# Two transformer layers: stick-breaking attention with FFN, latent attention with routed experts

A Trainium2 kernel in raw Bass, and a series of changes to it. Each change is traced through the code, then its result is given.

The sync engine streams weight units into seven `raw` slots; the scalar engine rounds each into a `hi` slot, the vector engine subtracts to form `lo`, and the tensor engine forms each weight product from three matmuls of these parts. After two attention layers and a dense FFN, a router picks two experts per token and builds a table of `items`: eight experts, plus second blocks for experts with more than 128 tokens. For each item the engines gather tokens by a `onehot` matmul, run seven chunks of gate, up and down products through `sl`, `hb` and `hTh`/`hTl`, copy the sum to `ysb`, and scatter it back into `x`. All order between engines comes from counting semaphores, four of which (`ysb_ready`, `eh_ready`, `ehT_ready`, `back_added`) start at one through a `nop`.

## The inputs

The reference program's inputs, by name, type and shape:

~~~text
x: float32 [1, 256, 1024]
g_mix: float32 [2, 1024]
g_ffn: float32 [2, 1024]
sb_w_qkv: float32 [1, 1024, 3072]
sb_w_o: float32 [1, 1024, 1024]
kv_g_src: float32 [1024]
kv_w_a: float32 [1024, 288]
kv_g_a: float32 [256]
kv_w_b: float32 [256, 2048]
kv_g_k_nope: float32 [64]
kv_g_k_pe: float32 [32]
mla_w_q_a: float32 [1, 1024, 384]
mla_g_q_a: float32 [1, 384]
mla_w_q_b: float32 [1, 384, 1536]
mla_g_q_nope: float32 [1, 64]
mla_g_q_pe: float32 [1, 32]
mla_w_o: float32 [1, 1024, 1024]
ffn_w_gate: float32 [1, 1024, 2816]
ffn_w_up: float32 [1, 1024, 2816]
ffn_w_down: float32 [1, 2816, 1024]
moe_w_router: float32 [1, 1024, 8]
moe_b_router: float32 [1, 8]
moe_w_gate: float32 [1, 8, 1024, 3584]
moe_w_up: float32 [1, 8, 1024, 3584]
moe_w_down: float32 [1, 8, 3584, 1024]
~~~

## The kernel

This version passes the check below. Parts that the changes do not touch are left out, as marked.

~~~python
from contextlib import ExitStack
import concourse.bass as bass
from concourse import mybir
ALL = slice(None)
F32 = mybir.dt.float32
F32R = mybir.dt.float32r
I32 = mybir.dt.int32
U32 = mybir.dt.uint32
ALU = mybir.AluOpType
ACT = mybir.ActivationFunctionType
AXX = mybir.AxisListType.X
P = 128
D = 1024
S = 256
T = S // P
KD = D // P
HEADS = 16
HD = 64
ROPE = 32
QK = HD + ROPE
RQ = 384
RKV = 256
FD = 2816
FT = FD // P
FE = 3584
NE = 8
CH = 512
NC = FE // CH
EPS = 1e-6
FAR = 4096.0
OVER = S * 2 // (P + 1)
ITEMS = NE + OVER
NEG = -1e30
UNIT = 2048
RAW, HI, LO = 7, 3, 3
G_MIX0, G_FFN0, G_KV, G_MIX1, G_FFN1, G_KVA, G_QA, G_KN, G_QN = 0, 8, 16, 24, 32, 40, 42, 45, 46
NG = 47
def shape_unit(tile, n, *dims):
    names = "abcd"[:len(dims)]
    return tile[:, 0:n].rearrange(f"p ({' '.join(names)}) -> p {' '.join(names)}", **dict(zip(names, dims)))
def plan(w):
    out = []
    def rows(src, r0, n, c0, c1):
        return src[r0 * P:(r0 + n) * P, c0:c1].rearrange("(k p) n -> p k n", p=P)
# ... lines 45 to 68 left out
def expert_plan():
    out = []
    for c in range(NC):
        out += [("gate", c, 0), ("gate", c, 1), ("up", c, 0), ("up", c, 1)]
        if c:
            out += [("down", c - 1, 0), ("down", c - 1, 1)]
    return out + [("down", NC - 1, 0), ("down", NC - 1, 1)]
def build(nc, x_d, gains_d, gpe_d, rope_d, gffn1_d, wr_d, br_d, w, eg, eu, ed, out_d):
    pre = plan(w)
    NPRE = len(pre)
# ... lines 79 to 82 left out
    NI = len(item_units)
    assert NI % RAW == 0 and NI % HI == 0 and NI % LO == 0
    with ExitStack() as ctx:
# ... lines 86 to 88 left out
        def put(name, shape, dt=F32, off=None):
            n = 4
            for s in shape[1:]:
                n *= s
            n = (n + 31) // 32 * 32
            o = at[0] if off is None else off
            if off is None:
                at[0] += n
            assert o + n <= end, (name, o + n - end)
            return nc.alloc_sbuf_tensor_at(name, shape, dt, offset=o)
        def sem(name):
            return ctx.enter_context(nc.semaphore(name))
# ... lines 101 to 126 left out
        def lay(*items):
            o, got = arena, []
            for name, shape, dt in items:
                got.append(put(name, shape, dt, off=o))
                n = 4
                for s in shape[1:]:
                    n *= s
                o += (n + 31) // 32 * 32
            return got
# ... lines 136 to 141 left out
            ("kf", [P, T, HEADS, QK], F32), ("q2", [P, T, HEADS, QK], F32), ("v2", [P, T, HEADS, HD], F32),
            ("kT2", [P, HEADS, S], F32), ("qT2", [P, HEADS, S], F32))
        o = arena + 4 * (2 * T * HEADS * QK + T * HEADS * HD + HEADS * S)
        kva, qa = put("kva", [P, T, RKV + ROPE], off=o), put("qa", [P, T, RQ], off=o + 2304)
        cTh, cTl = put("cTh", [P, 2, S], F32R, off=o + 5376), put("cTl", [P, 2, S], F32R, off=o + 7424)
        aTh, aTl = put("aTh", [P, 3, S], F32R, off=o + 9472), put("aTl", [P, 3, S], F32R, off=o + 12544)
        o = arena + 4 * (2 * T * HEADS * QK + T * HEADS * HD)
        ra, rb = put("ra", [P, HEADS, ROPE], off=o), put("rb", [P, HEADS, ROPE], off=o + 2048)
        s16, r16, i16 = (put(n, [P, 4, HEADS], off=o + 4096 + 256 * k) for k, n in enumerate(("s16", "r16", "i16")))
        mask, pm, pt, mx, nm, sm, rc = lay(
            ("mask", [P, 384], F32), ("pm", [P, 4, 384], F32), ("pt", [P, 4, 384], F32),
            ("mx", [P, HEADS, 2], F32), ("nm", [P, HEADS, 2], F32), ("sm", [P, HEADS, 2], F32), ("rc", [P, HEADS, 2], F32))
        (gbc, iota, onehot, ST, xgh, xgl, sl, hb, hTh, hTl, ysb, lg, mv, mi, ix, is1, is2, msk, gte, pex, ged,
         posm, cnt, rank, sel, slot, gt, ef, junk, tab) = lay(
            ("gbc", [P, D], F32), ("iota", [P, P], F32), ("onehot", [P, T, P], F32), ("ST", [P, S], F32),
            ("xgh", [P, KD, P], F32R), ("xgl", [P, KD, P], F32R), ("sl", [P, 2, CH], F32), ("hb", [P, 2, CH], F32),
            ("hTh", [P, 2, CH], F32R), ("hTl", [P, 2, CH], F32R), ("ysb", [P, D], F32),
            ("lg", [P, T, NE], F32), ("mv", [P, T, 8], F32), ("mi", [P, T, 8], U32), ("ix", [P, T, 8], F32),
            ("is1", [P, T, NE], F32), ("is2", [P, T, NE], F32), ("msk", [P, T, NE], F32), ("gte", [P, T, NE], F32),
            ("pex", [P, T], F32), ("ged", [P, T, 4], F32), ("posm", [P, T, NE], F32), ("cnt", [P, NE], F32),
            ("rank", [P, NE + 1], F32), ("sel", [P, OVER, NE], F32), ("slot", [P, T, ITEMS], F32),
            ("gt", [P, T, ITEMS], F32), ("ef", [P, 8], F32), ("junk", [P, NE], F32), ("tab", [P, 8], I32))
        ps = ctx.enter_context(nc.psum_tensor("ps", [P, 8, CH], F32))
        raw_landed = [sem(f"raw_landed{i}") for i in range(RAW)]
        hi_ready, lo_ready, units_used = sem("hi_ready"), sem("lo_ready"), sem("units_used")
        consts_in, x_in, ones_set, consts_ready = sem("consts_in"), sem("x_in"), sem("ones_set"), sem("consts_ready")
        dve_done, act_done, pool_done = sem("dve_done"), sem("act_done"), sem("pool_done")
        sumsq_ready, rms_ready, xs_ready = sem("sumsq_ready"), sem("rms_ready"), sem("xs_ready")
        xT_raw, xTh_ready, xT_ready = sem("xT_raw"), sem("xTh_ready"), sem("xT_ready")
        qkv_out = sem("qkv_out")
        z_ready, lnp_ready, sp_ready = sem("z_ready"), sem("lnp_ready"), sem("sp_ready")
        spm_ready, expo_ready, att_exp, att_ready = sem("spm_ready"), sem("expo_ready"), sem("att_exp"), sem("att_ready")
        oT_raw, oTh_ready, oT_ready = sem("oT_raw"), sem("oTh_ready"), sem("oT_ready")
        x_added = sem("x_added")
        silu_ready, h_ready, fTh_ready, fT_ready = (sem("silu_ready"), sem("h_ready"),
                                                              sem("fTh_ready"), sem("fT_ready"))
        low_out, low_scaled, lowT_raw, lowTh_ready, lowT_ready = (
            sem("low_out"), sem("low_scaled"), sem("lowT_raw"), sem("lowTh_ready"), sem("lowT_ready"))
        kvb_out, qb_out = sem("kvb_out"), sem("qb_out")
        kq_normed, kqT_raw, qT_out, kT_out = sem("kq_normed"), sem("kqT_raw"), sem("qT_out"), sem("kT_out")
        sc_ready, max_ready, p_exp, p_ready = sem("sc_ready"), sem("max_ready"), sem("p_exp"), sem("p_ready")
        pT_raw, pT_ready, mask_ready = sem("pT_raw"), sem("pT_ready"), sem("mask_ready")
        logits_ready, wr_ready, gap_ready, gexp_ready = sem("logits_ready"), sem("wr_ready"), sem("gap_ready"), sem("gexp_ready")
        msk_ready, pos_ready, route_ready, gbc_in, iota_ready = (
            sem("msk_ready"), sem("pos_ready"), sem("route_ready"), sem("gbc_in"), sem("iota_ready"))
        onehot_ready, gath_ready, xgh_ready, xg_ready, ST_raw, ST_ready = (
            sem("onehot_ready"), sem("gath_ready"), sem("xgh_ready"), sem("xg_ready"), sem("ST_raw"), sem("ST_ready"))
        esilu_ready, eh_ready, ehT_raw, ehTh_ready, ehT_ready = (
            sem("esilu_ready"), sem("eh_ready"), sem("ehT_raw"), sem("ehTh_ready"), sem("ehT_ready"))
        ysb_ready, back_ready, back_added, out_done = (
            sem("ysb_ready"), sem("back_ready"), sem("back_added"), sem("out_done"))
        def size(dims):
            n = 1
            for s in dims:
                n *= s
            return n
        def unit_floats(i):
            return size(pre[i][1])
        def halves(u, kind=None):
            dims = pre[u][1] if kind is None else ((2, D) if kind == "down" else (4, CH))
            return [shape_unit(r[u % len(r)], size(dims), *dims) for r in (hi, lo)]
        norm_after = {1: first["sbo"] + 4, 2: first["down"], 3: first["kva"] + 2, 4: NPRE}
        class Units:
            def __init__(self, one_unit):
                self.n, self.one_unit = 0, one_unit
            def until(self, n):
                while self.n < min(n, NPRE):
                    self.one_unit(self.n, self.n, unit_floats(self.n))
                    self.n += 1
        block = ctx.enter_context(nc.Block())
        @block.sync
        def _(sp):
            for u, (_, dims, src) in enumerate(pre):
                if u >= RAW:
                    sp.wait_ge(lo_ready, u - RAW + 1)
                dst = shape_unit(raw[u % RAW], size(dims), *dims)
                if isinstance(src, list):
                    for m, part in enumerate(src):
                        sp.dma_start(dst[:, :, m, :], part).then_inc(raw_landed[u % RAW], 16)
                else:
                    sp.dma_start(dst, src).then_inc(raw_landed[u % RAW], 16)
            def load_item(j, e):
                for i, (kind, c, q) in enumerate(item_units):
                    s = (NPRE + i) % RAW
                    sp.wait_ge(lo_ready, j * NI + (NPRE + i - RAW + 1))
                    if kind == "down":
                        r0 = c * CH + q * 2 * P
                        sp.dma_start(shape_unit(raw[s], UNIT, 2, D),
                                     ed[e, r0:r0 + 2 * P, :].rearrange("(p k) n -> p k n", k=2)
                                     ).then_inc(raw_landed[s], 16)
                    else:
                        src = eg if kind == "gate" else eu
                        sp.dma_start(shape_unit(raw[s], UNIT, 4, CH),
                                     src[e, q * 4 * P:(q + 1) * 4 * P, c * CH:(c + 1) * CH].rearrange(
                                         "(k p) n -> p k n", p=P)).then_inc(raw_landed[s], 16)
            with sp.Fori(0, NE) as j:
                load_item(j, j)
            sp.wait_ge(route_ready, 1)
            over = sp.value_load(tab[0:1, 1:2], min_val=0, max_val=OVER)
            with sp.If(over > 0):
                with sp.Fori(0, over) as r:
                    e = sp.value_load(tab[0:1, bass.ds(r + 2, 1)], min_val=0, max_val=NE - 1)
                    load_item(r + NE, e)
            sp.wait_ge(back_added, over * 4 + (4 * NE + 1))
            for t in range(T):
                sp.dma_start(out_d[t * P:(t + 1) * P, :], x[:, t, :]).then_inc(out_done, 16)
            sp.wait_ge(out_done, 16 * T)
        def landed(eng, u, j=None):
            s = u % RAW
            tails = sum(pre[v][0] == "tail" for v in range(s, min(u + 1, NPRE), RAW))
            uses = 16 * (u // RAW + 1 + tails)
            eng.wait_ge(raw_landed[s], uses if j is None else j * (16 * NI // RAW) + uses)
        @block.scalar
        def _(act):
            act.dma_start(x[:], x_d.rearrange("(t p) d -> p t d", p=P)).then_inc(x_in, 16)
            for dst, src in ((gains[:], gains_d), (gpe[:], gpe_d), (rope[:], rope_d.rearrange("(t p) a r -> p t a r", p=P)),
                             (wr[:], wr_d.rearrange("(k p) e -> p k e", p=P)), (br[:], br_d.partition_broadcast(P))):
                act.dma_start(dst, src).then_inc(consts_in, 16)
            def round_unit(u, n, floats, j=None):
                landed(act, n, j)
                if j is None and u >= HI:
                    act.wait_ge(units_used, u - HI + 1)
                elif j is not None:
                    act.wait_ge(units_used, j * NI + (n - HI + 1))
                act.activation(hi[n % HI][:, 0:floats], raw[n % RAW][:, 0:floats], ACT.Copy).then_inc(hi_ready, 1)
            units = Units(round_unit)
            def root(k, cols):
                act.wait_ge(sumsq_ready, k)
                act.activation(rt[:, 0:cols], ss[:, 0:cols], ACT.Sqrt, bias=eps[:]).then_inc(rms_ready, 1)
            def norm_transposed(n, g):
                for b in range(4):
                    act.wait_ge(xT_raw, 4 * n + b + 1)
                    if n:
                        act.wait_ge(units_used, norm_after[n])
                    for k in (2 * b, 2 * b + 1):
                        got = act.activation(xTh[:, k, :], ps[:, 4 + b, (k % 2) * S:(k % 2 + 1) * S], ACT.Copy,
                                             scale=gains[:, g + k:g + k + 1])
                    got.then_inc(xTh_ready, 1)
# ... lines 280 to 293 left out
            def log_part(h):
                act.wait_ge(z_ready, h + 1)
                act.activation(ab[:, h % 4, :], ps[:, h % 4, 0:384], ACT.Abs).then_inc(act_done, 1)
                act.wait_ge(act_done, 2 * h + 1)
                act.activation(ln_[:, h % 4, :], ab[:, h % 4, :], ACT.Exp, scale=-1.0).then_inc(act_done, 1)
                act.wait_ge(act_done, 2 * h + 2)
                act.activation(ln_[:, h % 4, :], ln_[:, h % 4, :], ACT.Ln, bias=one[:]).then_inc(lnp_ready, 1)
            def att_part(h):
                act.wait_ge(expo_ready, h + 1)
                act.activation(att[:, h % 4, :], ps[:, h % 4, 0:384], ACT.Exp).then_inc(att_exp, 1)
            def head_out(layer, p):
                act.wait_ge(oT_raw, 8 * layer + p + 1)
                act.activation(xTh[:, p, :], ps[:, 4 + p % 2, 0:S], ACT.Copy).then_inc(oTh_ready, 1)
# ... lines 307 to 369 left out
            act.activation(r16[:, 0:4, :], s16[:, 0:4, :], ACT.Sqrt, bias=eps[:]).then_inc(rms_ready, 1)
            for g in range(8):
                act.wait_ge(kqT_raw, 2 * g + 1)
                act.activation(qT2[0:QK, 2 * g:2 * g + 2, :], ps[0:QK, (2 * g) % 8, :].rearrange("p (h s) -> p h s", h=2),
                               ACT.Copy, scale=gains[0:QK, G_QN:G_QN + 1]).then_inc(qT_out, 1)
            scale = float(QK) ** -0.5
            def p_part(h):
                act.wait_ge(max_ready, h + 1)
                act.activation(pm[:, h % 4, 0:P], pm[:, h % 4, 0:P], ACT.Exp, scale=scale, bias=nm[:, h, 0:1],
                               accum_out=sm[:, h, 0:1]).then_inc(p_exp, 1)
                act.activation(pm[:, h % 4, P:384], pm[:, h % 4, P:384], ACT.Exp, scale=scale, bias=nm[:, h, 1:2],
                               accum_out=sm[:, h, 1:2]).then_inc(p_exp, 1)
            def pt_part(h):
                act.wait_ge(pT_raw, h + 1)
                act.activation(pt[:, h % 4, :], ps[:, 6 + h % 2, 0:384], ACT.Copy).then_inc(pT_ready, 1)
            for i in range(HEADS + 4):
                if i < HEADS:
                    p_part(i)
                if 2 <= i < HEADS + 2:
                    pt_part(i - 2)
                if i >= 5 and i % 2 == 1:
                    head_out(1, (i - 5) // 2)
            units.until(NPRE)
            root(8, T)
            act.dma_start(gbc[:], gffn1_d.partition_broadcast(P)).then_inc(gbc_in, 16)
            norm_transposed(4, G_FFN1)
            act.wait_ge(gap_ready, 1)
            act.activation(pex[:], ged[:, :, 0], ACT.Exp).then_inc(gexp_ready, 1)
            act.wait_ge(route_ready, 1)
            items = act.value_load(tab[0:1, 0:1], min_val=NE, max_val=ITEMS)
            act.nop().then_inc(ysb_ready, 1)
            with act.Fori(0, items) as j:
                done = [0]
                def item_until(n):
                    while done[0] < n:
                        round_unit(None, NPRE + done[0], UNIT, j)
                        done[0] += 1
                item_until(3)
                act.wait_ge(gath_ready, j + 1)
                act.activation(xgh[:], ps[:, 6:8, :].rearrange("p b (k s) -> p (b k) s", s=P), ACT.Copy).then_inc(xgh_ready, 1)
                def h_hi(c):
                    act.wait_ge(ehT_raw, j * NC + (c + 1))
                    act.activation(hTh[:, c % 2, :], ps[:, 6, :], ACT.Copy).then_inc(ehTh_ready, 1)
                for c in range(NC):
                    if c:
                        item_until(6 * c + 3)
                        h_hi(c - 1)
                    item_until(6 * c + 5 if c else 7)
                    act.wait_ge(units_used, j * NI + (NPRE + (6 * c + 2 if c else 4)))
                    act.wait_ge(eh_ready, j * NC + max(c, 1))
                    act.activation(sl[:, c % 2, :], ps[:, 2 * (c % 2), :], ACT.Silu).then_inc(esilu_ready, 1)
                item_until(NI)
                h_hi(NC - 1)
                act.wait_ge(units_used, j * NI + (NPRE + NI))
                act.activation(ysb[:], ps[:, 4:6, :].rearrange("p b n -> p (b n)"), ACT.Copy).then_inc(ysb_ready, 1)
        @block.vector
        def _(dve):
            steps = [0]
            def after(ins):
                steps[0] += 1
                ins.then_inc(dve_done, 1)
                dve.wait_ge(dve_done, steps[0])
            def subtract_unit(u, n, floats, j=None):
                dve.wait_ge(hi_ready, n + 1 if j is None else j * NI + (n + 1))
                dve.tensor_tensor(lo[n % LO][:, 0:floats], raw[n % RAW][:, 0:floats],
                                  hi[n % HI][:, 0:floats].bitcast(F32), ALU.subtract).then_inc(lo_ready, 1)
            units = Units(subtract_unit)
            def reciprocal_root(k, cols):
                dve.wait_ge(rms_ready, k)
                after(dve.reciprocal(rs[:, 0:cols], rt[:, 0:cols]))
            def normalise(k):
                for t in range(T):
                    got = dve.tensor_tensor_reduce(xs[:, t, :], x[:, t, :], x[:, t, :], 1.0 / D, 0.0, ALU.mult, ALU.add,
                                                   ss[:, t:t + 1])
                got.then_inc(sumsq_ready, 1)
                reciprocal_root(k, T)
                for t in range(T):
                    dve.tensor_scalar(xs[:, t, :], x[:, t, :], rs[:, t:t + 1], None, ALU.mult).then_inc(xs_ready, 1)
            def norm_transposed(n, g):
                for b in range(4):
                    dve.wait_ge(xTh_ready, 4 * n + b + 1)
                    for k in (2 * b, 2 * b + 1):
                        got = dve.scalar_tensor_tensor(
                            out=xTl[:, k, :], in0=ps[:, 4 + b, (k % 2) * S:(k % 2 + 1) * S], scalar=gains[:, g + k:g + k + 1],
                            in1=xTh[:, k, :].bitcast(F32), op0=ALU.mult, op1=ALU.subtract)
                    got.then_inc(xT_ready, 1)
            def add_projection(n, name, count):
                dve.wait_ge(units_used, first[name] + count)
                dve.tensor_tensor(x[:].rearrange("p t d -> p (t d)"), x[:].rearrange("p t d -> p (t d)"),
                                  ps[:, 0:4, :].rearrange("p b n -> p (b n)"), ALU.add).then_inc(x_added, 1)
                dve.wait_ge(x_added, n + 1)
# ... lines 461 to 471 left out
            def softplus_part(h):
                dve.wait_ge(lnp_ready, h + 1)
                dve.scalar_tensor_tensor(out=spb[:, h % 4, :], in0=ps[:, h % 4, 0:384], scalar=0.0, in1=ln_[:, h % 4, :],
                                         op0=ALU.max, op1=ALU.add).then_inc(sp_ready, 1)
            def head_out(layer, p):
                dve.wait_ge(oTh_ready, 8 * layer + p + 1)
                dve.tensor_tensor(xTl[:, p, :], ps[:, 4 + p % 2, 0:S], xTh[:, p, :].bitcast(F32),
                                  ALU.subtract).then_inc(oT_ready, 1)
# ... lines 480 to 518 left out
            def rotate(dst, src, other, t, heads):
                cos = rope[:, t, 0, :].unsqueeze(1).to_broadcast([P, heads, ROPE])
                sin = rope[:, t, 1, :].unsqueeze(1).to_broadcast([P, heads, ROPE])
                half = ROPE // 2
                dve.tensor_tensor(other[:, :, 0:half], src[:, :, half:ROPE], sin[:, :, 0:half], ALU.mult)
                after(dve.tensor_tensor(other[:, :, half:ROPE], src[:, :, 0:half], sin[:, :, half:ROPE], ALU.mult))
                after(dve.tensor_tensor(src, src, cos, ALU.mult))
                after(dve.tensor_tensor(dst, src, other, ALU.add))
# ... lines 527 to 542 left out
            def head_squares(src, dim, row):
                tmp = sq[:, 0:HEADS * dim].rearrange("p (h d) -> p h d", d=dim)
                after(dve.scalar_tensor_tensor(out=tmp, in0=src, scalar=1.0 / dim, in1=src, op0=ALU.mult, op1=ALU.mult))
                after(dve.tensor_reduce(s16[:, row, :], tmp, AXX, ALU.add))
# ... lines 547 to 568 left out
            def head_scale(src, dim, row):
                return dve.tensor_tensor(src, src, i16[:, row, :].unsqueeze(2).to_broadcast([P, HEADS, dim]), ALU.mult)
# ... lines 571 to 592 left out
            def max_part(h):
                dve.wait_ge(sc_ready, h + 1)
                after(dve.tensor_tensor(pm[:, h % 4, :], ps[:, h % 4, 0:384], mask[:], ALU.add))
                dve.tensor_reduce(mx[:, h, 0:1], pm[:, h % 4, 0:P], AXX, ALU.max)
                after(dve.tensor_reduce(mx[:, h, 1:2], pm[:, h % 4, P:384], AXX, ALU.max))
                dve.tensor_scalar(nm[:, h, :], mx[:, h, :], -float(QK) ** -0.5, None, ALU.mult).then_inc(max_ready, 1)
            def share_part(h):
                dve.wait_ge(p_exp, 2 * h + 2)
                after(dve.reciprocal(rc[:, h, :], sm[:, h, :]))
                dve.tensor_scalar(pm[:, h % 4, 0:P], pm[:, h % 4, 0:P], rc[:, h, 0:1], None, ALU.mult).then_inc(p_ready, 1)
                dve.tensor_scalar(pm[:, h % 4, P:384], pm[:, h % 4, P:384], rc[:, h, 1:2], None,
                                  ALU.mult).then_inc(p_ready, 1)
# ... lines 605 to 623 left out
            for t in range(T):
                after(dve.max(mv[:, t, :], lg[:, t, :]))
                after(dve.max_index(mi[:, t, :], mv[:, t, :], lg[:, t, :]))
            dve.tensor_tensor(ged[:, :, 0], mv[:, :, 1], mv[:, :, 0], ALU.subtract).then_inc(gap_ready, 1)
# ... lines 628 to 637 left out
                after(dve.tensor_scalar(gte[:, t, :], is1[:, t, :], ged[:, t, 2:3], None, ALU.mult))
                after(dve.scalar_tensor_tensor(out=gte[:, t, :], in0=is2[:, t, :], scalar=ged[:, t, 3:4], in1=gte[:, t, :],
                                               op0=ALU.mult, op1=ALU.add))
            dve.wait_ge(pos_ready, 1)
            for t in range(T):
                after(dve.scalar_tensor_tensor(out=posm[:, t, :], in0=msk[:, t, :], scalar=-FAR,
                                               in1=ps[:, 1, t * NE:(t + 1) * NE], op0=ALU.mult, op1=ALU.add))
                after(dve.tensor_scalar(posm[:, t, :], posm[:, t, :], FAR, None, ALU.add))
            after(dve.tensor_scalar(cnt[:], ps[:, 1, 2 * NE:3 * NE], float(P), None, ALU.is_gt))
            after(dve.memset(rank[:], 0.0))
            for e in range(NE):
                after(dve.tensor_tensor(rank[:, e + 1:e + 2], rank[:, e:e + 1], cnt[:, e:e + 1], ALU.add))
            for r in range(OVER):
                after(dve.scalar_tensor_tensor(out=sel[:, r, :], in0=rank[:, 0:NE], scalar=float(r), in1=cnt[:],
                                               op0=ALU.is_equal, op1=ALU.mult))
            after(dve.tensor_copy(slot[:, :, 0:NE], posm[:]))
            after(dve.tensor_copy(gt[:, :, 0:NE], gte[:]))
            for r in range(OVER):
                for t in range(T):
                    after(dve.tensor_tensor_reduce(junk[:], posm[:, t, :], sel[:, r, :], 1.0, -float(P), ALU.mult, ALU.add,
                                                   slot[:, t, NE + r:NE + r + 1]))
                    after(dve.tensor_tensor_reduce(junk[:], gte[:, t, :], sel[:, r, :], 1.0, 0.0, ALU.mult, ALU.add,
                                                   gt[:, t, NE + r:NE + r + 1]))
                after(dve.tensor_tensor_reduce(junk[:], iota8[:], sel[:, r, :], 1.0, 0.0, ALU.mult, ALU.add,
                                               ef[:, 2 + r:3 + r]))
            after(dve.tensor_copy(ef[:, 1:2], rank[:, NE:NE + 1]))
            after(dve.tensor_scalar(ef[:, 0:1], rank[:, NE:NE + 1], float(NE), None, ALU.add))
            dve.tensor_copy(tab[:, 0:2 + OVER], ef[:, 0:2 + OVER]).then_inc(route_ready, 1)
            dve.wait_ge(route_ready, 1)
            items = dve.value_load(tab[0:1, 0:1], min_val=NE, max_val=ITEMS)
            for counts_from_one in (eh_ready, ehT_ready, back_added):
                dve.nop().then_inc(counts_from_one, 1)
            with dve.Fori(0, items) as j:
                for t in range(T):
                    got = dve.tensor_scalar(onehot[:, t, :], iota[:], slot[:, t, bass.ds(j, 1)], None, ALU.is_equal)
                got.then_inc(onehot_ready, 1)
                done = [0]
                def item_until(n):
                    while done[0] < n:
                        subtract_unit(None, NPRE + done[0], UNIT, j)
                        done[0] += 1
                item_until(3)
                dve.wait_ge(xgh_ready, j + 1)
                dve.tensor_tensor(xgl[:], ps[:, 6:8, :].rearrange("p b (k s) -> p (b k) s", s=P), xgh[:].bitcast(F32),
                                  ALU.subtract).then_inc(xg_ready, 1)
                dve.wait_ge(ST_raw, j + 1)
                dve.tensor_copy(ST[:], ps[:, 4, 0:S]).then_inc(ST_ready, 1)
                def h_lo(c):
                    dve.wait_ge(ehTh_ready, j * NC + (c + 1))
                    dve.tensor_tensor(hTl[:, c % 2, :], ps[:, 6, :], hTh[:, c % 2, :].bitcast(F32),
                                      ALU.subtract).then_inc(ehT_ready, 1)
                for c in range(NC):
                    if c:
                        item_until(6 * c + 3)
                        h_lo(c - 1)
                    item_until(6 * c + 5 if c else 7)
                    dve.wait_ge(esilu_ready, j * NC + (c + 1))
                    dve.tensor_tensor(hb[:, c % 2, :], sl[:, c % 2, :], ps[:, 2 * (c % 2) + 1, :], ALU.mult).then_inc(eh_ready, 1)
                item_until(NI)
                h_lo(NC - 1)
                for n in range(4):
                    t, half = n // 2, n % 2
                    dve.wait_ge(back_ready, j * 4 + (n + 1))
                    xo = x[:, t, half * CH:(half + 1) * CH]
                    dve.scalar_tensor_tensor(out=xo, in0=ps[:, 6 + n % 2, :], scalar=gt[:, t, bass.ds(j, 1)], in1=xo,
                                             op0=ALU.mult, op1=ALU.add).then_inc(back_added, 1)
        @block.gpsimd
        def _(pool):
# ... lines 706 to 715 left out
            def diagonal(tile):
                v = tile.rearrange("p (b n) -> p b n", b=3)[:, 0:3:2, :]
                return pool.affine_select(out=v, in_=v, compare_op=ALU.is_gt, fill=0.0, base=0,
                                          pattern=[[0, 2], [1, P]], channel_multiplier=-1)
            for i in range(HEADS + 2):
                if i < HEADS:
                    pool.wait_ge(sp_ready, i + 1)
                    diagonal(spb[:, i % 4, :]).then_inc(spm_ready, 1)
                if i >= 2:
# ... lines 725 to 736 left out
        def _(pe):
            def three(out, a, b, start, stop):
                pe.matmul(out, a[0], b[0], start=start, stop=False, skip_group_check=True)
                pe.matmul(out, a[0], b[1], start=False, stop=False, skip_group_check=True)
                return pe.matmul(out, a[1], b[0], start=False, stop=stop, skip_group_check=True)
            def both(h, l, *at):
                return h[at], l[at]
            def transpose_x(n):
                pe.wait_ge(xs_ready, 2 * (n if n < 3 else n - 1) + 2)
                for b in range(4):
                    for k in (2 * b, 2 * b + 1):
                        for t in range(T):
                            o = (k % 2) * S + t * P
                            got = pe.transpose(ps[:, 4 + b, o:o + P], xs[:, t, k * P:(k + 1) * P], ident[:])
                    got.then_inc(xT_raw, 1)
            def split(u):
                pe.wait_ge(lo_ready, u + 1)
                return halves(u)
# ... lines 755 to 785 left out
            def z_part(h):
                if h >= 4:
                    pe.wait_ge(att_exp, h - 3)
                r = slice(HD * (h % 2), HD * (h % 2) + HD)
                pe.matmul(ps[:, h % 4, 0:S], kT[r, h // 2, 0:P], qT[r, h // 2, :], start=True, stop=False, skip_group_check=True)
                pe.matmul(ps[:, h % 4, S:384], kT[r, h // 2, P:S], qT[r, h // 2, P:S], start=False, stop=False,
                          skip_group_check=True).then_inc(z_ready, 1)
            def sum_part(h):
                pe.wait_ge(spm_ready, h + 1)
                sp0, sp1 = spb[:, h % 4, 0:S], spb[:, h % 4, S:384]
                pe.matmul(ps[:, h % 4, 0:S], ntri[:], sp0, start=False, stop=False, skip_group_check=True)
                pe.matmul(ps[:, h % 4, P:S], nones[:], sp1, start=False, stop=False, skip_group_check=True)
                pe.matmul(ps[:, h % 4, S:384], ntri[:], sp1, start=False, stop=True, skip_group_check=True).then_inc(expo_ready, 1)
# ... lines 799 to 847 left out
            def low(name, cols, a_h, a_l, bank):
                for q in range(2):
                    wh, wl = split(first[name] + q)
                    for t in range(T):
                        for kk in range(4):
                            k = 4 * q + kk
                            got = three(ps[:, bank + t, 0:cols], both(a_h, a_l, ALL, k, slice(t * P, t * P + P)),
                                        both(wh, wl, ALL, kk, slice(0, cols)), k == 0, k == 7)
                    got.then_inc(units_used, 1)
            def low_transposed(src, tiles, scaled):
                pe.wait_ge(low_scaled, scaled)
                for k in range(tiles):
                    for t in range(T):
                        o = (k % 2) * S + t * P
                        got = pe.transpose(ps[:, 2 + k // 2, o:o + P], src[:, t, k * P:(k + 1) * P], ident[:])
                got.then_inc(lowT_raw, 1)
# ... lines 864 to 902 left out
            def score_part(h):
                if h >= 4:
                    pe.wait_ge(max_ready, h - 3)
                pe.matmul(ps[:, h % 4, 0:P], qT2[0:QK, h, 0:P], kT2[0:QK, h, 0:P], start=True, stop=True, skip_group_check=True)
                pe.matmul(ps[:, h % 4, P:384], qT2[0:QK, h, P:S], kT2[0:QK, h, :], start=True, stop=True,
                          skip_group_check=True).then_inc(sc_ready, 1)
            def turn_part(h):
                pe.wait_ge(p_ready, 2 * h + 2)
                if h >= 2:
                    pe.wait_ge(pT_ready, h - 1)
                for b in range(3):
                    got = pe.transpose(ps[:, 6 + h % 2, b * P:(b + 1) * P], pm[:, h % 4, b * P:(b + 1) * P], ident[:])
                got.then_inc(pT_raw, 1)
            for i in range(HEADS + 3):
                if i < HEADS:
                    score_part(i)
                if 2 <= i < HEADS + 2:
                    turn_part(i - 2)
                if i >= 3:
                    v_part(1, i - 3, lambda t, h: v2[:, t, h, :], pt, pT_ready)
            projection("mlo", xTh, xTl, KD, lambda k: pe.wait_ge(oT_ready, 8 + k + 1))
            transpose_x(4)
            pe.wait_ge(xT_ready, 20)
            pe.wait_ge(wr_ready, 2)
            for t in range(T):
                for k in range(KD):
                    got = three(ps[:, 0, t * NE:(t + 1) * NE], both(xTh, xTl, ALL, k, slice(t * P, t * P + P)),
                                both(wrh, wrl, ALL, k), k == 0, k == KD - 1)
            got.then_inc(logits_ready, 1)
            pe.wait_ge(msk_ready, 1)
            pe.matmul(ps[:, 1, 0:NE], before[:], msk[:, 0, :], start=True, stop=True)
            pe.matmul(ps[:, 1, NE:2 * NE], before[:], msk[:, 1, :], start=True, stop=False)
            pe.matmul(ps[:, 1, NE:2 * NE], ones[:], msk[:, 0, :], start=False, stop=True)
            pe.matmul(ps[:, 1, 2 * NE:3 * NE], ones[:], msk[:, 0, :], start=True, stop=False)
            pe.matmul(ps[:, 1, 2 * NE:3 * NE], ones[:], msk[:, 1, :], start=False, stop=True).then_inc(pos_ready, 1)
            pe.wait_ge(route_ready, 1)
            items = pe.value_load(tab[0:1, 0:1], min_val=NE, max_val=ITEMS)
            with pe.Fori(0, items) as j:
                pe.wait_ge(onehot_ready, j + 1)
                pe.wait_ge(back_added, j * 4 + 1)
                for k in range(KD):
                    for t in range(T):
                        got = pe.matmul(ps[:, 6 + k // 4, (k % 4) * P:(k % 4 + 1) * P], xs[:, t, k * P:(k + 1) * P],
                                        onehot[:, t, :], start=t == 0, stop=t == T - 1)
                got.then_inc(gath_ready, 1)
                pe.wait_ge(ysb_ready, j + 1)
                for t in range(T):
                    got = pe.transpose(ps[:, 4, t * P:(t + 1) * P], onehot[:, t, :], ident[:])
                got.then_inc(ST_raw, 1)
                pe.wait_ge(xg_ready, j + 1)
                done = [0]
                def item_split(kind):
                    n = NPRE + done[0]
                    done[0] += 1
                    pe.wait_ge(lo_ready, j * NI + (n + 1))
                    return halves(n, kind)
                def hidden(c, n):
                    for q in range(2):
                        wh, wl = item_split("gate")
                        for kk in range(4):
                            k = 4 * q + kk
                            got = three(ps[:, 2 * (c % 2) + n, :], both(xgh, xgl, ALL, k), both(wh, wl, ALL, kk), k == 0, k == 7)
                        got.then_inc(units_used, 1)
                def turn(c):
                    pe.wait_ge(eh_ready, j * NC + (c + 2))
                    pe.wait_ge(ehT_ready, j * NC + (c + 1))
                    for q in range(2):
                        for k in range(2):
                            i = 2 * q + k
                            got = pe.transpose(ps[:, 6, i * P:(i + 1) * P], hb[:, c % 2, 2 * P * q + k:2 * P * (q + 1):2], ident[:])
                    got.then_inc(ehT_raw, 1)
                def down(c):
                    if c == 0:
                        pe.wait_ge(ST_ready, j + 1)
                    pe.wait_ge(ehT_ready, j * NC + (c + 2))
                    for q in range(2):
                        wh, wl = item_split("down")
                        for k in range(2):
                            i = 2 * q + k
                            for half in range(2):
                                got = three(ps[:, 4 + half, :], both(hTh, hTl, ALL, c % 2, slice(i * P, (i + 1) * P)),
                                            both(wh, wl, ALL, k, slice(half * CH, (half + 1) * CH)),
                                            c == 0 and i == 0, c == NC - 1 and i == 3)
                        got.then_inc(units_used, 1)
                for c in range(NC):
                    pe.wait_ge(eh_ready, j * NC + max(c, 1))
                    hidden(c, 0)
                    if c:
                        turn(c - 1)
                    hidden(c, 1)
                    if c:
                        down(c - 1)
                turn(NC - 1)
                down(NC - 1)
                pe.wait_ge(ysb_ready, j + 2)
                for n in range(4):
                    t, half = n // 2, n % 2
                    if n >= 2:
                        pe.wait_ge(back_added, j * 4 + n)
                    pe.matmul(ps[:, 6 + n % 2, :], ST[:, t * P:(t + 1) * P], ysb[:, half * CH:(half + 1) * CH],
                              start=True, stop=True).then_inc(back_ready, 1)
def rope_table():
    import numpy as np
    freq = np.float32(10000.0) ** (-np.arange(0, ROPE, 2, dtype=np.float32) / np.float32(ROPE))
    ang = np.arange(S, dtype=np.float32)[:, None] * freq[None, :]
    cos, sin = np.cos(ang), np.sin(ang)
    return np.stack([np.concatenate([cos, cos], 1), np.concatenate([-sin, sin], 1)], 1).astype(np.float32)
def kernel(**inputs):
    import numpy as np
    import concourse.bacc as bacc
    from concourse.bass_utils import run_bass_kernel_spmd
    f = {k: np.ascontiguousarray(v) for k, v in inputs.items()}
    rest = np.ones((1, ROPE + 32), np.float32)
    gains = np.concatenate([
        f["g_mix"][0].reshape(KD, P), f["g_ffn"][0].reshape(KD, P), f["kv_g_src"].reshape(KD, P),
        f["g_mix"][1].reshape(KD, P), f["g_ffn"][1].reshape(KD, P), f["kv_g_a"].reshape(2, P),
        f["mla_g_q_a"].reshape(3, P), np.concatenate([f["kv_g_k_nope"].reshape(1, HD), rest], 1),
        np.concatenate([f["mla_g_q_nope"].reshape(1, HD), rest], 1)]).T
    gpe = np.broadcast_to(np.stack([f["kv_g_k_pe"], f["mla_g_q_pe"][0]])[None], (P, 2, ROPE))
    arrays = {
        "x": f["x"][0], "gains": gains, "gpe": gpe, "rope": rope_table(), "g_ffn1": f["g_ffn"][1],
        "w_router": f["moe_w_router"][0], "b_router": f["moe_b_router"][0],
        "w_qkv": f["sb_w_qkv"][0], "w_sbo": f["sb_w_o"][0], "w_gate": f["ffn_w_gate"][0], "w_up": f["ffn_w_up"][0],
        "w_down": f["ffn_w_down"][0], "w_kva": f["kv_w_a"], "w_kvb": f["kv_w_b"], "w_qa": f["mla_w_q_a"][0],
        "w_qb": f["mla_w_q_b"][0], "w_mlo": f["mla_w_o"][0],
        "e_gate": f["moe_w_gate"][0], "e_up": f["moe_w_up"][0], "e_down": f["moe_w_down"][0],
    }
    arrays = {k: np.ascontiguousarray(v) for k, v in arrays.items()}
    nc = bacc.Bacc("TRN2", target_bir_lowering=False, num_devices=1)
    d = {k: nc.dram_tensor(k, a.shape, F32, kind="ExternalInput").ap() for k, a in arrays.items()}
    out = nc.dram_tensor("out", (S, D), F32, kind="ExternalOutput").ap()
# ... lines 1034 to 1038 left out
~~~

## The check

Each version is built for the chip and then run in the instruction-level simulator with its race detector on. The run must end, and the outputs must be finite and agree with the reference within bounds. A version can fail by a data race (a PSUM bank conflict among them), a semaphore race, a deadlock, NaN or inf, wrong values, a read of memory that it has not written, or a refusal by the build. The simulator fills memory that was never written with NaN and refuses most reads of bytes that still belong to an earlier tile.

## Change 1, to the kernel above

~~~diff
--- before.py
+++ after.py
@@ -964,8 +964,8 @@
                             got = three(ps[:, 2 * (c % 2) + n, :], both(xgh, xgl, ALL, k), both(wh, wl, ALL, kk), k == 0, k == 7)
                         got.then_inc(units_used, 1)
                 def turn(c):
-                    pe.wait_ge(eh_ready, j * NC + (c + 2))
-                    pe.wait_ge(ehT_ready, j * NC + (c + 1))
+                    pe.wait_ge(eh_ready, j * NC + (c + 1))
+                    pe.wait_ge(ehT_ready, j * NC + c)
                     for q in range(2):
                         for k in range(2):
                             i = 2 * q + k
~~~

The change lowers by one the counts that `turn(c)` waits for on `eh_ready` and `ehT_ready`, leaving the `nop` increments and all other waits as they are. Two things are to be checked: whether `turn(c)` transposes `hb[:, c % 2, :]` only after the vector engine has written chunk `c` there, and whether its writes to `ps[:, 6, :]` follow the `hTl` subtraction of chunk `c - 1`.

`dve.tensor_tensor(hb[:, c % 2, :], ...)` adds 1 to `eh_ready`, and the `nop` has already added 1. Chunk `c` of item `j` therefore brings the count to `j * NC + c + 2`, while `turn(c)` goes on at `j * NC + (c + 1)`. In item 0, `turn(0)` asks for 1 on `eh_ready` and 0 on `ehT_ready`, both met before any chunk.

The multiplication of chunk 0 follows the `Silu`, which waits for `NPRE + 4` units, the end of `hidden(0, 1)`. The tensor engine meanwhile runs the 24 matmuls of `hidden(1, 0)`, whose units 4 and 5 are subtracted in `item_until(7)` ahead of that multiplication, and then the first transpose of `hb[:, 0, :]`. No wait orders this read against the vector engine's write.

For `ps[:, 6, :]` and `c >= 1`, `down(c - 1)` stands ahead of `turn(c)` and waits for `ehT_ready` at `j * NC + (c + 1)`, the subtraction of chunk `c - 1`. Before `turn(0)`, `pe.wait_ge(xg_ready, j + 1)` covers the bank. That place holds; the access to `hb` is a data race.

Verdict: it fails with a data race.

Result: the version failed with a data race.

~~~text
RaceCondition: Single-core race (core 0)
WRITE(hb_125) without proper synchronization with prior op READ(hb_125) which is PE instruction #2712, but this WRITE is only synchronized with PE instructions through #2687.
Prior Instruction I-5973 :  PE Matmult wait:S[ehT_ready]>=R[PE_tmp_5873] out=[dt.float32@ps_set+3072:[[4096, 128], [1, 128]]] in=[dt.float32@ident_66_set:[[128, 128], [1, 128]], dt.float32@hb_125_set:[[1024, 128], [2, 128]]] start_tensor_calc=True stop_tensor_calc=True is_transpose=True tile_size=(128, 128) tile_position=(0, 0) 
Current Instruction I-2663 : DVE TensorTensor wait:S[esilu_ready]>=R[DVE_tmp_2660] out=[dt.float32@hb_125_set:[[1024, 128], [1, 512]]] in=[dt.float32@sl_124_set:[[1024, 128], [1, 512]], dt.float32@ps_set+512:[[4096, 128], [1, 512]]] op=AluOpType.mult  update:S[eh_ready]++1
~~~

## Change 2, to the kernel above

~~~diff
--- before.py
+++ after.py
@@ -169,7 +169,7 @@
         sumsq_ready, rms_ready, xs_ready = sem("sumsq_ready"), sem("rms_ready"), sem("xs_ready")
         xT_raw, xTh_ready, xT_ready = sem("xT_raw"), sem("xTh_ready"), sem("xT_ready")
         qkv_out = sem("qkv_out")
-        z_ready, lnp_ready, sp_ready = sem("z_ready"), sem("lnp_ready"), sem("sp_ready")
+        z_ready, abs_ready, lnp_ready, sp_ready = sem("z_ready"), sem("abs_ready"), sem("lnp_ready"), sem("sp_ready")
         spm_ready, expo_ready, att_exp, att_ready = sem("spm_ready"), sem("expo_ready"), sem("att_exp"), sem("att_ready")
         oT_raw, oTh_ready, oT_ready = sem("oT_raw"), sem("oTh_ready"), sem("oT_ready")
         x_added = sem("x_added")
@@ -242,7 +242,7 @@
                 with sp.Fori(0, over) as r:
                     e = sp.value_load(tab[0:1, bass.ds(r + 2, 1)], min_val=0, max_val=NE - 1)
                     load_item(r + NE, e)
-            sp.wait_ge(back_added, over * 4 + (4 * NE + 1))
+            sp.wait_ge(back_added, over * 4 + 4 * NE)
             for t in range(T):
                 sp.dma_start(out_d[t * P:(t + 1) * P, :], x[:, t, :]).then_inc(out_done, 16)
             sp.wait_ge(out_done, 16 * T)
@@ -397,7 +397,6 @@
             act.activation(pex[:], ged[:, :, 0], ACT.Exp).then_inc(gexp_ready, 1)
             act.wait_ge(route_ready, 1)
             items = act.value_load(tab[0:1, 0:1], min_val=NE, max_val=ITEMS)
-            act.nop().then_inc(ysb_ready, 1)
             with act.Fori(0, items) as j:
                 done = [0]
                 def item_until(n):
@@ -416,7 +415,7 @@
                         h_hi(c - 1)
                     item_until(6 * c + 5 if c else 7)
                     act.wait_ge(units_used, j * NI + (NPRE + (6 * c + 2 if c else 4)))
-                    act.wait_ge(eh_ready, j * NC + max(c, 1))
+                    act.wait_ge(eh_ready, j * NC + max(c - 1, 0))
                     act.activation(sl[:, c % 2, :], ps[:, 2 * (c % 2), :], ACT.Silu).then_inc(esilu_ready, 1)
                 item_until(NI)
                 h_hi(NC - 1)
@@ -665,8 +664,6 @@
             dve.tensor_copy(tab[:, 0:2 + OVER], ef[:, 0:2 + OVER]).then_inc(route_ready, 1)
             dve.wait_ge(route_ready, 1)
             items = dve.value_load(tab[0:1, 0:1], min_val=NE, max_val=ITEMS)
-            for counts_from_one in (eh_ready, ehT_ready, back_added):
-                dve.nop().then_inc(counts_from_one, 1)
             with dve.Fori(0, items) as j:
                 for t in range(T):
                     got = dve.tensor_scalar(onehot[:, t, :], iota[:], slot[:, t, bass.ds(j, 1)], None, ALU.is_equal)
@@ -939,13 +936,13 @@
             items = pe.value_load(tab[0:1, 0:1], min_val=NE, max_val=ITEMS)
             with pe.Fori(0, items) as j:
                 pe.wait_ge(onehot_ready, j + 1)
-                pe.wait_ge(back_added, j * 4 + 1)
+                pe.wait_ge(back_added, j * 4)
                 for k in range(KD):
                     for t in range(T):
                         got = pe.matmul(ps[:, 6 + k // 4, (k % 4) * P:(k % 4 + 1) * P], xs[:, t, k * P:(k + 1) * P],
                                         onehot[:, t, :], start=t == 0, stop=t == T - 1)
                 got.then_inc(gath_ready, 1)
-                pe.wait_ge(ysb_ready, j + 1)
+                pe.wait_ge(ysb_ready, j)
                 for t in range(T):
                     got = pe.transpose(ps[:, 4, t * P:(t + 1) * P], onehot[:, t, :], ident[:])
                 got.then_inc(ST_raw, 1)
@@ -964,8 +961,8 @@
                             got = three(ps[:, 2 * (c % 2) + n, :], both(xgh, xgl, ALL, k), both(wh, wl, ALL, kk), k == 0, k == 7)
                         got.then_inc(units_used, 1)
                 def turn(c):
-                    pe.wait_ge(eh_ready, j * NC + (c + 2))
-                    pe.wait_ge(ehT_ready, j * NC + (c + 1))
+                    pe.wait_ge(eh_ready, j * NC + (c + 1))
+                    pe.wait_ge(ehT_ready, j * NC + c)
                     for q in range(2):
                         for k in range(2):
                             i = 2 * q + k
@@ -974,7 +971,7 @@
                 def down(c):
                     if c == 0:
                         pe.wait_ge(ST_ready, j + 1)
-                    pe.wait_ge(ehT_ready, j * NC + (c + 2))
+                    pe.wait_ge(ehT_ready, j * NC + (c + 1))
                     for q in range(2):
                         wh, wl = item_split("down")
                         for k in range(2):
@@ -985,7 +982,7 @@
                                             c == 0 and i == 0, c == NC - 1 and i == 3)
                         got.then_inc(units_used, 1)
                 for c in range(NC):
-                    pe.wait_ge(eh_ready, j * NC + max(c, 1))
+                    pe.wait_ge(eh_ready, j * NC + max(c - 1, 0))
                     hidden(c, 0)
                     if c:
                         turn(c - 1)
@@ -994,11 +991,11 @@
                         down(c - 1)
                 turn(NC - 1)
                 down(NC - 1)
-                pe.wait_ge(ysb_ready, j + 2)
+                pe.wait_ge(ysb_ready, j + 1)
                 for n in range(4):
                     t, half = n // 2, n % 2
                     if n >= 2:
-                        pe.wait_ge(back_added, j * 4 + n)
+                        pe.wait_ge(back_added, j * 4 + (n - 1))
                     pe.matmul(ps[:, 6 + n % 2, :], ST[:, t * P:(t + 1) * P], ysb[:, half * CH:(half + 1) * CH],
                               start=True, stop=True).then_inc(back_ready, 1)
 def rope_table():
~~~

The change removes the `nop` increments of `ysb_ready`, `eh_ready`, `ehT_ready` and `back_added`, lowers the waits on them by one, and creates a semaphore `abs_ready`. Two things are to be checked: whether every wait on these four semaphores still stands for the same finished work, and whether the first item's writes to `ps` are ordered after earlier reads where a wait is now for zero.

Chunk `c` of item `j` now brings `eh_ready` and `ehT_ready` to `j * NC + c + 1`. `turn(c)` asks `eh_ready` for that, and `down(c)` asks `ehT_ready`. `turn(c)` asks `ehT_ready` for chunk `c - 1`; `hidden(c, 0)` and the `Silu` ask for chunk `c - 2`, or for the previous item's last chunk when `c` is 0 or 1. `back_added` rises by 4 per item: `j * 4` means all earlier items, `j * 4 + (n - 1)` means add `n - 2`, the last reader of bank `6 + n % 2`, and `over * 4 + 4 * NE` means every item. `ysb_ready` at `j` and `j + 1` means copies through items `j - 1` and `j`. Every count and wait fell by the same 1, and the diff gives `abs_ready` no user.

In item 0, the gather writes banks 6 and 7 and the transposes write bank 4; `pe.wait_ge(xT_ready, 20)` already ended the norm's reads of banks 4 to 7. `hidden` writes banks 0 to 3 after `pe.wait_ge(route_ready, 1)`, which the `tab` copy raises after the vector engine's routing and projection reads. `turn(0)` writes bank 6 after `pe.wait_ge(xg_ready, j + 1)`.

Verdict: it passes the check.

Result: the version passed the check.

## Change 3, to the kernel above

~~~diff
--- before.py
+++ after.py
@@ -416,7 +416,7 @@
                         h_hi(c - 1)
                     item_until(6 * c + 5 if c else 7)
                     act.wait_ge(units_used, j * NI + (NPRE + (6 * c + 2 if c else 4)))
-                    act.wait_ge(eh_ready, j * NC + max(c, 1))
+                    act.wait_ge(eh_ready, j * NC + max(c - 1, 0))
                     act.activation(sl[:, c % 2, :], ps[:, 2 * (c % 2), :], ACT.Silu).then_inc(esilu_ready, 1)
                 item_until(NI)
                 h_hi(NC - 1)
~~~

The change lowers by one the `eh_ready` count that the scalar engine waits for before each `Silu`, with the initial `nop` increment kept. Two things are to be checked: whether the `Silu` into `sl[:, c % 2, :]` follows the multiplication that last read that half, and whether the `units_used` wait before it, together with the `eh_ready` wait in `turn`, orders these two at every `c`, across items included.

The multiplication of chunk `c - 2` is the last reader of `sl[:, c % 2, :]` inside an item. Counting the `nop`, it brings `eh_ready` to `j * NC + c`. The scalar engine now asks for `j * NC + (c - 1)`, which for `c >= 2` proves only chunk `c - 3`, so this wait alone leaves the half unprotected.

The units decide. `hidden(0, 0)` and `hidden(0, 1)` use 4; each later `c` uses 2 in `hidden(c, 0)`, 2 in `hidden(c, 1)` and 2 in `down(c - 1)`. `6 * c + 2` is therefore the last unit of `hidden(c, 1)`. Ahead of it in the tensor program stands `turn(c - 1)`, which waits for `eh_ready` at `j * NC + (c + 1)`: chunk `c - 1` multiplied, and chunk `c - 2` before it.

For `c = 0` the 4 units follow the previous item's `turn(6)`, whose wait is `(j - 1) * 7 + 8`, all seven chunks with the `nop`. That also covers `c = 1`, whose half chunk 5 read last. In item 0 these two halves have no earlier multiplication. Every `Silu` follows the read it must follow.

Verdict: it passes the check.

Result: the version passed the check.

## Change 4, on top of change 2

This one passes the check and is taken as given; a later change starts from it.

~~~diff
--- before.py
+++ after.py
@@ -169,7 +169,7 @@
         sumsq_ready, rms_ready, xs_ready = sem("sumsq_ready"), sem("rms_ready"), sem("xs_ready")
         xT_raw, xTh_ready, xT_ready = sem("xT_raw"), sem("xTh_ready"), sem("xT_ready")
         qkv_out = sem("qkv_out")
-        z_ready, abs_ready, lnp_ready, sp_ready = sem("z_ready"), sem("abs_ready"), sem("lnp_ready"), sem("sp_ready")
+        z_ready, lnp_ready, sp_ready = sem("z_ready"), sem("lnp_ready"), sem("sp_ready")
         spm_ready, expo_ready, att_exp, att_ready = sem("spm_ready"), sem("expo_ready"), sem("att_exp"), sem("att_ready")
         oT_raw, oTh_ready, oT_ready = sem("oT_raw"), sem("oTh_ready"), sem("oT_ready")
         x_added = sem("x_added")
~~~

## Change 5, to the kernel above

~~~diff
--- before.py
+++ after.py
@@ -985,7 +985,7 @@
                                             c == 0 and i == 0, c == NC - 1 and i == 3)
                         got.then_inc(units_used, 1)
                 for c in range(NC):
-                    pe.wait_ge(eh_ready, j * NC + max(c, 1))
+                    pe.wait_ge(eh_ready, j * NC + max(c - 1, 0))
                     hidden(c, 0)
                     if c:
                         turn(c - 1)
~~~

The change lowers by one the `eh_ready` count that the tensor engine waits for before `hidden(c, 0)`, with the initial `nop` increment kept. Two things are to be checked: whether `hidden(c, 0)` and `hidden(c, 1)` overwrite their `ps` banks only after the `Silu` and multiplication of their last chunk, and whether the first item's writes to banks 0 and 1 follow the routing reads.

`hidden(c, 0)` and `hidden(c, 1)` write banks `2 * (c % 2)` and the one after it. The `Silu` of chunk `c - 2` read the first and its multiplication the second; the multiplication waits for `esilu_ready`, so its increment stands for both reads. With the `nop` that increment brings `eh_ready` to `j * NC + c`, one more than the new wait asks for.

In trip `c - 1` the tensor engine has already passed `turn(c - 2)`, whose wait is `j * NC + ((c - 2) + 2)`, exactly `j * NC + c`. So for `c >= 2` both banks are free before `hidden(c, 0)` is issued. For `c` of 0 or 1, the last users are chunks 6 and 5 of the previous item, and its `turn(6)` waited for `(j - 1) * 7 + 8`, all seven chunks.

In item 0, `posm` and `cnt` read bank 1 inside `after(...)`, and the logits of bank 0 had become `lg` before `dve.max` read it. The `tab` copy that raises `route_ready` comes after these and after the projection add's read of banks 0 to 3, and the tensor engine passes `pe.wait_ge(route_ready, 1)` before its loop.

Verdict: it passes the check.

Result: the version passed the check.

## Change 6, on top of change 4

~~~diff
--- before.py
+++ after.py
@@ -397,6 +397,7 @@
             act.activation(pex[:], ged[:, :, 0], ACT.Exp).then_inc(gexp_ready, 1)
             act.wait_ge(route_ready, 1)
             items = act.value_load(tab[0:1, 0:1], min_val=NE, max_val=ITEMS)
+            act.nop().then_inc(ysb_ready, 1)
             with act.Fori(0, items) as j:
                 done = [0]
                 def item_until(n):
~~~

The change adds a `nop` on the scalar engine that increments `ysb_ready` once before the item loop, leaving every wait on it as it is. Two things are to be checked: whether `wait_ge(ysb_ready, j + 1)` before the last matmuls proves that item `j` has been copied into `ysb`, and whether the transposes into `ps[:, 4, :]` follow the previous item's copy out of that bank.

`ysb_ready` now has two sources: the new `nop`, worth 1, and one increment per `ysb` copy. After item `j` is copied the count is `j + 2`, but the wait before the last matmuls asks for `j + 1`. In item 0 it asks for 1, which the `nop` supplies before any copy. The copy itself waits for `NPRE + NI` units, the end of `down(NC - 1)`, and the tensor engine goes from that same matmul straight to the one that reads `ysb[:, 0:CH]`.

Those bytes have never been written as `ysb`. In the arena `ysb` starts 7808 floats in, and `v2` spans floats 6144 to 8192 after `kf` and `q2` of 3072 each, so 384 of the 512 columns that the matmul reads were last owned by `v2`. On a chip it could take old values.

The transposes into `ps[:, 4, :]` wait for `ysb_ready` at `j`, now only `j - 1` copies. Nothing else orders item `j - 1`'s copy before them, a second fault; it needs item 1, and the read of `ysb` ends item 0.

Verdict: it reads memory that it has not written, or goes out of bounds.

Result: the version read memory that it had not written, or went out of bounds.

~~~text
RuntimeError: Attempt to read data for sbuf tensor ysb_128 (id: 85) accessed memory that's potentially conflicting with
  - v2_97 (line 98, 
~~~

## Change 7, to the kernel above

~~~diff
--- before.py
+++ after.py
@@ -939,13 +939,13 @@
             items = pe.value_load(tab[0:1, 0:1], min_val=NE, max_val=ITEMS)
             with pe.Fori(0, items) as j:
                 pe.wait_ge(onehot_ready, j + 1)
-                pe.wait_ge(back_added, j * 4 + 1)
+                pe.wait_ge(back_added, j * 4)
                 for k in range(KD):
                     for t in range(T):
                         got = pe.matmul(ps[:, 6 + k // 4, (k % 4) * P:(k % 4 + 1) * P], xs[:, t, k * P:(k + 1) * P],
                                         onehot[:, t, :], start=t == 0, stop=t == T - 1)
                 got.then_inc(gath_ready, 1)
-                pe.wait_ge(ysb_ready, j + 1)
+                pe.wait_ge(ysb_ready, j)
                 for t in range(T):
                     got = pe.transpose(ps[:, 4, t * P:(t + 1) * P], onehot[:, t, :], ident[:])
                 got.then_inc(ST_raw, 1)
~~~

The change lowers by one the `back_added` and `ysb_ready` counts that the tensor engine waits for at the start of each item, with the `nop` increments kept. Two things are to be checked: whether the gather matmuls into `ps` banks 6 and 7 follow the previous item's last read of them, and whether the `onehot` transposes into `ps[:, 4, :]` follow the previous item's `ysb` copy.

The previous item's adds read banks 6, 7, 6, 7. With the `nop`, `back_added` at `j * 4` stands for `j * 4 - 1` adds, so for `j >= 1` the add `n = 3` of item `j - 1`, which reads bank 7, is left uncounted. `pe.wait_ge(onehot_ready, j + 1)` stands just ahead. That increment is on the vector engine's `onehot` comparison of item `j`, issued after this add. The Trainium skill's PSUM page calls the VectorE queue strict FIFO, so the add has taken its input when the comparison completes. In item 0, `pe.wait_ge(xT_ready, 20)` has already ended the norm's reads of both banks.

For `ps[:, 4, :]`, `ysb_ready` at `j` with the `nop` proves `j - 1` copies, one short. But the tensor engine ended item `j - 1` behind `pe.wait_ge(ysb_ready, j + 2)`, which for that item is `j + 1`: the `nop` and `j` copies, item `j - 1` included. In item 0, the `xT_ready` wait covers bank 4 too. Both writes stay ordered after the reads.

Verdict: it passes the check.

Result: the version passed the check.
